# A change to a kernel

A Trainium2 kernel in raw Bass. Each change is traced through the code before it is run; then its result is given, and at the end why.

## The inputs

From the reference program:

~~~python
D_MODEL = 2048
BATCH = 1
SEQ = 256
DEPTH = 2
DEC_BATCH = 1
DEC_SEQ = 64
PAST_LEN = 256
CHUNK = 64
N_A = (DEPTH + 1) // 2
N_C = DEPTH // 2
EPS = 1e-6
RET_HEADS = 8
RET_DK = 128
RET_DV = 128
RET_WIDTH = RET_HEADS * RET_DV
POOL_WINDOWS = (2, 4, 8, 16)
POOL_GROUPS = 4
POOL_WIDTH = D_MODEL // 2
POOL_GROUP_DIM = POOL_WIDTH // POOL_GROUPS
POOL_BUF = max(POOL_WINDOWS) - 1
IN_A = 2 * RET_HEADS * RET_DK + 2 * RET_WIDTH + POOL_WIDTH
ML_HEADS = 8
ML_DK = 128
ML_DV = 256
ML_QK = ML_HEADS * ML_DK
ML_V = ML_HEADS * ML_DV
ML_CONV = 4
IN_C = 2 * ML_QK + 2 * ML_V + 2 * ML_HEADS
D_FF = 5632
FFN_CONV = 3
kernel_name = 'streaming_retention_pool_mlstm_convffn'
_drawn_inputs = setup_inputs
def setup_inputs(seed: int = 0) -> dict:
    key = jax.random.key(seed)
    ks = iter(jax.random.split(key, 40))
    nrm = lambda shape, scale: scale * jax.random.normal(next(ks), shape, jnp.float32)
    return {
        'x_prompt': nrm((BATCH, SEQ, D_MODEL), 1.0),
        'x_sample': nrm((DEC_BATCH, DEC_SEQ, D_MODEL), 1.0),
        'state_ret': nrm((N_A, DEC_BATCH, RET_HEADS, RET_DK, RET_DV), 0.3),
        'cache_pool': nrm((N_A, DEC_BATCH, POOL_BUF, POOL_WIDTH), 1.0),
        'state_mlstm_C': nrm((N_C, DEC_BATCH, ML_HEADS, ML_DK, ML_DV), 0.3),
        'state_mlstm_n': nrm((N_C, DEC_BATCH, ML_HEADS, ML_DK), 0.3),
        'state_mlstm_m': nrm((N_C, DEC_BATCH, ML_HEADS), 1.0),
        'cache_mlstm_conv': nrm((N_C, DEC_BATCH, ML_CONV - 1, 2 * ML_QK), 1.0),
        'cache_ffn_conv': nrm((DEPTH, DEC_BATCH, FFN_CONV - 1, D_FF), 1.0),
        'norm_mix': 1.0 + nrm((DEPTH, D_MODEL), 0.02),
        'norm_ffn': 1.0 + nrm((DEPTH, D_MODEL), 0.02),
        'norm_final': 1.0 + nrm((D_MODEL,), 0.02),
        'w_in_a': nrm((N_A, D_MODEL, IN_A), D_MODEL ** -0.5),
        'w_pool': nrm((N_A, POOL_GROUPS, POOL_GROUP_DIM, POOL_GROUP_DIM), POOL_GROUP_DIM ** -0.5),
        'pool_scale': 1.0 + nrm((N_A, POOL_WIDTH), 0.1),
        'w_out_a': nrm((N_A, RET_WIDTH + POOL_WIDTH, D_MODEL), (RET_WIDTH + POOL_WIDTH) ** -0.5),
        'w_in_c': nrm((N_C, D_MODEL, IN_C), D_MODEL ** -0.5),
        'conv_c_w': nrm((N_C, ML_CONV, 2 * ML_QK), 0.5),
        'conv_c_b': nrm((N_C, 2 * ML_QK), 0.01),
        'b_i': nrm((N_C, ML_HEADS), 0.1),
        'b_f': jnp.linspace(3.0, 6.0, ML_HEADS, dtype=jnp.float32)[None, :] + nrm((N_C, ML_HEADS), 0.1),
        'ml_norm': 1.0 + nrm((N_C, ML_V), 0.02),
        'w_out_c': nrm((N_C, ML_V, D_MODEL), ML_V ** -0.5),
        'w_up': nrm((DEPTH, D_MODEL, D_FF), D_MODEL ** -0.5),
        'w_gate': nrm((DEPTH, D_MODEL, D_FF), D_MODEL ** -0.5),
        'ffn_conv_w': nrm((DEPTH, FFN_CONV, D_FF), 0.6),
        'ffn_conv_b': nrm((DEPTH, D_FF), 0.01),
        'w_down': nrm((DEPTH, D_FF, D_MODEL), D_FF ** -0.5),
    }
def setup_inputs(seed=0):
    import zlib
    import numpy as np
    out = dict(_drawn_inputs(seed))
    spreads = {}
    factors = {'norm_final': 2.91, 'ml_norm': 7.11, 'ffn_conv_b': 7.157}
    for name, (base, spread) in spreads.items():
        noise = np.random.default_rng([zlib.crc32(name.encode()), seed]).standard_normal(out[name].shape)
        drawn = base * np.exp(spread * noise) if base else spread * noise
        out[name] = __import__('jax').numpy.asarray(drawn.astype(out[name].dtype))
    for name, factor in factors.items():
        out[name] = (out[name] * factor).astype(out[name].dtype)
    return out
~~~

## The kernel

This version passes the check below. Parts that the changes do not touch are left out, as marked.

~~~python
from contextlib import ExitStack, contextmanager
import numpy as np
import concourse.bass as bass
from concourse import mybir
F32 = mybir.dt.float32
F32R = mybir.dt.float32r
ALU = mybir.AluOpType
ACT = mybir.ActivationFunctionType
P = 128
D_MODEL, SEQ, DEC_SEQ, PAST_LEN = 2048, 256, 64, 256
T = SEQ + DEC_SEQ
HEADS, DK = 8, 128
RET_DV, ML_DV = 128, 256
POOL_WIDTH, POOL_GROUPS, POOL_BUF = 1024, 4, 15
ML_CONV, FFN_CONV = 4, 3
D_FF, EPS = 5632, 1e-6
KT = D_MODEL // P
FT = D_FF // P
BLOCKS = (16, 16, 12)
RING = 4
UK, UM = 4, 2
UW = UK * UM * P
WIDE_LO = 512 - T
# ... lines 24 to 26 left out
U_OUTA = U_POOL + POOL_GROUPS * 4
U_FFN0 = U_OUTA + KT // UM * 4
# ... lines 29 to 32 left out
U_OUTC = U_ML + GATE_UNITS + HEADS * 12
U_FFN1 = U_OUTC + KT // UM * 4
# ... lines 35 to 37 left out
PR_OUTA = PR_POOL + POOL_GROUPS
PR_FFN0 = PR_OUTA + KT // UM
FFN_PAIRS = FT + len(BLOCKS) * KT // UM
FFN_GROUPS = FFN_PAIRS // 2
PR_ML = PR_FFN0 + FFN_PAIRS
PR_OUTC = PR_ML + HEADS * 3
PR_FFN1 = PR_OUTC + KT // UM
# ... lines 45 to 47 left out
        self.at, self.width = {}, 0
    def add(self, name, width):
        self.at[name] = (self.width, width)
# ... lines 51 to 60 left out
CON = Layout()
# ... lines 62 to 65 left out
class Count:
    def __init__(self, sem):
        self.sem, self.base, self.n, self.i, self.per = sem, 0, 0, None, 0
    def inc(self, ins):
        ins.then_inc(self.sem, 1)
        self.n += 1
    def value(self):
        known = self.base + self.n
        return known if self.i is None else self.i * self.per + known
@contextmanager
def counted(engine, trips, per):
    for c, k in per:
        assert c.i is None
        c.base, c.n = c.base + c.n, 0
    with engine.Fori(0, trips) as i:
        for c, k in per:
            c.i, c.per = i, k
        yield i
    for c, k in per:
        assert c.n == k, (c.sem, c.n, k)
        c.base, c.n, c.i, c.per = c.base + k * trips, 0, None, 0
class Unit:
# ... lines 88 to 93 left out
    def number(self, add=0):
        return self.first + add if self.i is None else self.i * self.per + (self.first + add)
    def turn(self, scale, add):
        known = self.first // RING * scale + add
        return known if self.i is None else self.i * (self.per // RING * scale) + known
# ... lines 99 to 101 left out
def trunk_kernel(nc, x_in, weights, w_pool_in, cols_in, consts_in, ret_tables_in, ret_state_in, ml_state_in,
                 y_out, ret_out, pool_out, c_out, m_out, conv_out, ffn_out, m_scratch):
    with ExitStack() as ctx:
        def sb(name, width, dt=F32, parts=P):
            return ctx.enter_context(nc.sbuf_tensor(name, [parts, width], dt))
        def sem(name):
# ... lines 108 to 114 stand in the diff
        con = sb("con", CON.width)
        rt = sb("rt", T)
# ... lines 117 to 123 stand in the diff
        def piece(width, restart=False):
            if restart:
                used[0] = 0
            at = used[0]
            used[0] += width
            assert used[0] <= WORK, used
            return work[:, at:at + width]
        EXT = POOL_BUF + SEQ + POOL_BUF + DEC_SEQ
        SC = SEQ + P + DEC_SEQ
        w_pool = piece(2048, restart=True)
        sin_r = piece(T)
        ret_table, ret_s0 = piece(RET_TABLE), piece(RET_DV)
        heads_only = used[0]
        first_sq = work[:, heads_only + 6 * T:heads_only + 6 * T + 16 * T]
        q_t, k_pad, q_swap, k_swap, cos_r = (piece(w) for w in (T, 3 * P, T, T, T))
        v_pad, z_g, tanh_g, gate = (piece(w) for w in (3 * P, T, T, T))
        k_t, v_t = k_pad[:, 0:T], v_pad[:, 0:T]
        k_tok, v_tok = piece(3 * P), piece(3 * P)
        s_t = piece(SC)
        q_dec = piece(DEC_SEQ)
        s_new = piece(2 * RET_DV)
        o_sq, o_std, o_rs, mix = (piece(T) for _ in range(4))
        pool_ext = piece(2 * EXT)
        assert 5 * T >= 4 * EXT
        pool_a, pool_b = (work[:, heads_only + n * EXT:heads_only + (n + 2) * EXT] for n in (0, 2))
        pooled = piece(2 * T)
        pool_rows = piece(8 * 2 * POOL_BUF)
        QE = 3 + SEQ + 3 + DEC_SEQ
# ... lines 152 to 155 left out
        qk_ext = piece(2 * QE, restart=True)
        qk_pad, qk_tanh = piece(2 * QP), piece(2 * QW)
        qk = qk_pad.rearrange("p (m t) -> p m t", m=2)[:, :, 0:QW]
        conv_rows = piece(16 * 2 * 3)
        g_rows, g_pair, g_tok = piece(TP), piece(TP), piece(TP)
        num_sq, h_n, o_tanh = piece(3 * ML_DV), piece(3 * ML_DV), piece(2 * T)
        g_i, g_f, g_e, g_u, g_l, g_b = (v[:, n * T:(n + 1) * T] for v in (num_sq, h_n, o_tanh) for n in (0, 1))
        g_m = piece(8)
        m_b = piece(TP)
        late_x, dw = piece(4 * P), piece(4 * P)
        sm_t = dw
        iw_b, q_iw = piece(DEC_SEQ), piece(P)
        kw_tok = piece(TP)
        vm_pad, vm_tok = piece(2 * TP), piece(3 * VW)
        c_in, c_new = piece(VW), piece(2 * VW)
        o_z = piece(2 * T)
        floor_, floor_sq, m_std, m_rs = (piece(3) for _ in range(4))
        GE = 2 + SEQ + 2 + DEC_SEQ
        GW = GE - 2
# ... lines 175 to 181 stand in the diff
        def z_tile(t):
            return z.rearrange("p (h k t) -> p h k t", h=2, k=KT)[:, :, t, :]
        def two(ap, width=T):
            return ap.rearrange("p (m t) -> p m t", m=2)
        def tile(ap, t):
            return ap[:, bass.ds(t * T, T)]
        def tiles(ap, t):
            return ap[:, bass.ds(t * T, 2 * T)]
        def high(ap, t):
            return ap[:, bass.ds(t * 2 * T, T)]
        def low(ap, t):
            return ap[:, bass.ds(t * 2 * T + T, T)]
        def highs(ap, t):
            return two(ap[:, bass.ds(t * 2 * T, 4 * T)], 2 * T)[:, :, 0:T]
        def lows(ap, t):
            return two(ap[:, bass.ds(t * 2 * T, 4 * T)], 2 * T)[:, :, T:2 * T]
        def col(name, i=0, at=0):
            return cols[:, bass.ds(i + (COL[name] + at), 1)]
        ident, ones = con[:, CON["ident"]:CON["ident"] + P], con[:, CON["ones"]:CON["ones"] + P]
# ... lines 201 to 204 left out
        gb = ctx.enter_context(nc.psum_tensor("gb", [P, 4, 512], F32))
        ab = ctx.enter_context(nc.psum_tensor("ab", [P, 4, 512], F32))
        def bank(b, m):
            return gb[:, 2 * b + m, 0:T]
        def banks(b):
            return gb[:, 2 * b:2 * b + 2, 0:T]
        def lows_of(b):
            return gb[:, 2 * b:2 * b + 2, T:T + WIDE_LO]
        left_bank = ab[:, 1, :].rearrange("p (u c) -> p u c", u=2)
        def both(ap):
            return ap.unsqueeze(1).to_broadcast([P, 2, T])
        def sems(text):
            return [sem(name) for name in text.split()]
# ... lines 218 to 220 left out
        zeros_ready, first_a_hi, first_w_hi, first_a, first_w = sems(
            "zeros_ready first_a_hi first_w_hi first_a first_w")
        mix_loaded, cols_loaded, con_loaded, w_pool_loaded, ret_table_loaded, ret_s0_loaded, c_loaded = sems(
            "mix_loaded cols_loaded con_loaded w_pool_loaded ret_table_loaded ret_s0_loaded c_loaded")
        ret_stored, c_stored, y_stored, rows_stored = sems("ret_stored c_stored y_stored rows_stored")
        hi_ready, lo_ready, unit_used, pair_taken = sems("hi_ready lo_ready unit_used pair_taken")
        a_hi_ready, a_ready, sq_done, pool_step = sems("a_hi_ready a_ready sq_done pool_step")
        norm_sum, norm_std, rt_ready = sems("norm_sum norm_std rt_ready")
        first_squares, first_sum, last_added, last_squares, z_ready, rt_half = sems(
            "first_squares first_sum last_added last_squares z_ready rt_half")
        dve_step, = sems("dve_step")
        qk_raw, qk_ready, ret_intra, v_tok_ready, ret_state, mix_ready = sems(
            "qk_raw qk_ready ret_intra v_tok_ready ret_state mix_ready")
        ret_scores, v_turned, ret_summed, ret_sq_sum = sems("ret_scores v_turned ret_summed ret_sq_sum")
        gate_tanh, ret_sq, ret_std, mix_hi = sems("gate_tanh ret_sq ret_std mix_hi")
        b_ready, = sems("b_ready")
        pooled_ready, pool_summed, pool_hi = sems("pooled_ready pool_summed pool_hi")
        conv_ready, up_ready, f_ready, gelu_ready, up_hi = sems("conv_ready up_ready f_ready gelu_ready up_hi")
        gates_dve, gates_act, gates_turned, gates_tok = sems(
            "gates_dve gates_act gates_turned gates_tok")
        rows_in_dram, m_loaded = sems("rows_in_dram m_loaded")
        qk_conv, qk_tanh_ready, qk_silu, late_ready, iw_ready, dw_ready, ml_intra, vm_tok_ready = sems(
            "qk_conv qk_tanh_ready qk_silu late_ready iw_ready dw_ready ml_intra vm_tok_ready")
        ml_scores, vm_turned, ml_summed, num_sq_ready, ml_state, ml_var, ml_std, ml_rs = sems(
            "ml_scores vm_turned ml_summed num_sq_ready ml_state ml_var ml_std ml_rs")
# ... lines 246 to 253 stand in the diff
                down_unit, down_pair = unit0 + 4 * k, pair0 + k
                out.append((f, k, unit0, pair0, down_unit, down_pair))
                unit0, pair0, f = down_unit + KT // UM * (k // UK), down_pair + KT // UM, f + k
            return out
        block = ctx.enter_context(nc.Block())
        @block.sync
        def _(sp):
            def load(u):
                if u.i is not None or u.first >= RING:
                    sp.wait_ge(lo_ready, u.number(1 - RING))
                sp.dma_start(raw[:, u.slot * UW:(u.slot + 1) * UW],
                             weights[bass.ds(u.number(), 1)].rearrange("o p n -> p (o n)"))\
# ... lines 266 to 270 left out
            def head_row(array, h):
                return array[bass.ds(h, 1)].rearrange("o p n -> p (o n)")
# ... lines 273 to 275 left out
            for k in range(UK):
                part = slice(k * UM * P, (k + 1) * UM * P)
# ... lines 278 to 316 left out
            def load_m(h):
                sp.dma_start(m_b, m_scratch[bass.ds(h, 1)].to_broadcast([P, TP])).then_inc(m_loaded, 16)
# ... lines 319 to 342 left out
            sp.wait_ge(f_ready, FT)
# ... lines 344 to 352 left out
        def _(pool):
            step = Count(pool_step)
            def add_square(t, sem_, at):
                pool.wait_ge(pool_step, step.value())
                pool.wait_ge(sem_, at)
                pool.wait_ge(cols_loaded, 16)
                step.inc(nc.gpsimd.tensor_tensor(sq_one[:], tile(x, t), tile(x, t), ALU.mult))
                pool.wait_ge(pool_step, step.value())
                step.inc(nc.gpsimd.tensor_tensor(sq_sum[:], sq_sum[:], sq_one[:], ALU.add))
            def squares(norm, pair, pairs=KT // 2):
                if norm > 1:
                    pool.wait_ge(norm_sum, norm)
                step.inc(nc.gpsimd.memset(sq_sum[:], 0.0))
                with counted(pool, pairs, [(step, 4)]) as i:
                    for m in range(2):
                        add_square(i * 2 + m, pair_taken, i + (pair + 1))
                pool.wait_ge(pool_step, step.value())
# ... lines 370 to 375 left out
        def _(pe):
            def unit(u, kg, groups, act, b, taken=None, outs=UM):
                pe.wait_ge(lo_ready, u.number(1))
                if kg == 0 and taken is not None:
                    pe.wait_ge(pair_taken, taken)
                for m in range(outs):
                    for k in range(UK):
                        at = u.slot * UW + (k * outs + m) * P
                        hi, lo = high(act, kg * UK + k), low(act, kg * UK + k)
                        for n, (w, v) in enumerate(((w_hi, hi), (w_hi, lo), (w_lo, hi))):
                            last = nc.tensor.matmul(bank(b, m), w[:, at:at + P], v,
                                                    start=kg == k == n == 0,
                                                    stop=kg == groups - 1 and k == UK - 1 and n == 2)
                last.then_inc(unit_used, 1)
            def left_of(u, q, quads, act):
                for k in range(UK):
                    t = (q * UK + k) * 2 * T + T + WIDE_LO
                    w = w_hi[:, u.slot * UW:(u.slot + 2) * UW].rearrange("p (u k c) -> p u k c", u=2, k=UK)
# ... lines 394 to 403 stand in the diff
                if q == 0:
                    pe.wait_ge(left_saved, group)
                last = left_of(u, q, quads, act)
                if final:
                    last.then_inc(left_summed, 1)
                def high_weights(p):
                    if q == 0:
                        pe.wait_ge(pair_taken, taken + p)
                    for m in range(UM):
                        for k in range(UK):
                            at, t = u.plus(p).slot * UW + (k * UM + m) * P, (q * UK + k) * 2 * T
                            nc.tensor.matmul(gb[:, 2 * p + m, :], w_hi[:, at:at + P], act[:, t:t + 512],
                                             start=q == k == 0, stop=False)
                def low_weights(p):
                    pe.wait_ge(lo_ready, u.number(p + 1))
                    for m in range(UM):
                        for k in range(UK):
                            at, t = u.plus(p).slot * UW + (k * UM + m) * P, (q * UK + k) * 2 * T
                            last = nc.tensor.matmul(bank(p, m), w_lo[:, at:at + P], act[:, t:t + T],
                                                    start=False, stop=final and k == UK - 1)
                    last.then_inc(unit_used, 1)
# ... lines 425 to 441 stand in the diff
                return nc.tensor.matmul(out, lhs, rhs, start=start, stop=stop)
            def first_norm():
                pe.wait_ge(con_loaded, 16)
                pe.wait_ge(first_sum, 1)
                small(ab[:, 0, 0:T], ones, first_sq[:, 0:T]).then_inc(norm_sum, 1)
            def norm(k):
                pe.wait_ge(sq_done, k)
                small(ab[:, 0, 0:T], ones, sq_sum[:]).then_inc(norm_sum, 1)
            def turn(out, src, width, parts=P):
                return nc.tensor.transpose(out, src, ident[0:parts, 0:parts])
# ... lines 452 to 505 left out
            def first_unit():
                for k in range(UK):
# ... lines 508 to 515 left out
                    for m in range(UM):
                        at, hi, lo = (k * UM + m) * P, high(a, k), low(a, k)
# ... lines 518 to 552 left out
            def out_pairs(unit0, pair0, after_step, before_step):
                for kg in range(4):
                    before_step(kg)
                    unit(Unit(unit0 + kg), kg, 4, b, 0, pair0 - 1)
                    after_step(kg)
                for kg in range(4):
                    unit(Unit(unit0 + 4 + kg), kg, 4, b, 1, pair0)
                with pe.Fori(0, KT // UM // 2 - 1) as i:
                    for p in range(2):
                        for kg in range(4):
                            unit(Unit(unit0 + 8 + 4 * p + kg, i, 8), kg, 4, b, p, i * 2 + (pair0 + 1 + p))
            def after_a(kg):
                if kg == 1:
                    pool_product(3)
            def before_a(kg):
# ... lines 568 to 574 stand in the diff
                        for q in range(4):
                            pe.wait_ge(a_ready, a_base + 2 * q + 2)
                            wide_quad(Unit(u0 + 2 * q), q, 4, a, p0 - 1, group)
                            if q == 1:
                                norm(k_norm)
                        done = 1
                    with pe.Fori(0, k // 2 - done) as i:
                        for q in range(4):
                            wide_quad(Unit(u0 + 8 * done + 2 * q, i, 8), q, 4, a, i * 2 + (p0 + 2 * done - 1),
                                      i + (group + done))
                    group += k // 2
                    quads = k // UK
                    for q in range(quads):
                        pe.wait_ge(f_ready, f_base + f // 2 + 2 * q + 2)
                        wide_quad(Unit(down_u + 2 * q), q, quads, b, down_p - 1, group)
                    if quads == 4:
                        with pe.Fori(0, 3) as i:
                            for q in range(4):
                                wide_quad(Unit(down_u + 8 + 2 * q, i, 8), q, 4, b, i * 2 + (down_p + 1), i + (group + 1))
                    else:
                        for g in range(1, 4):
                            for q in range(quads):
                                wide_quad(Unit(down_u + 2 * (quads * g + q)), q, quads, b, down_p + 2 * g - 1,
                                          group + g, last and g == 3)
                    group += 4
            ffn(U_FFN0, PR_FFN0, 1, 8, 0, 0)
# ... lines 601 to 706 left out
        def _(act):
            def split(u):
# ... lines 709 to 714 left out
                nc.scalar.activation(w_hi[:, at:at + UW], raw[:, at:at + UW], ACT.Copy).then_inc(hi_ready, 1)
            def a_upper(p, weight, sem_, at):
                act.wait_ge(sem_, at)
                act.wait_ge(mix_loaded if weight == "mix0" else cols_loaded, 16)
# ... lines 719 to 737 left out
            def ret_mix(h):
                act.wait_ge(mix_ready, h + 1)
                act.wait_ge(cols_loaded, 16)
                nc.scalar.activation(high(b, h), mix, ACT.Copy).then_inc(mix_hi, 1)
# ... lines 742 to 805 left out
            def out_pairs(unit0, pair0, weight, extra):
                for kg in range(4):
                    split(Unit(unit0 + AHEAD + kg))
                    extra(kg)
                with act.Fori(0, KT // UM - 1) as i:
                    for kg in range(4):
                        split(Unit(unit0 + AHEAD + 4 + kg, i, 4))
                        if kg == 1:
                            a_upper(i, weight, pair_taken, i + (pair0 + 1))
# ... lines 815 to 817 left out
            out_pairs(U_OUTA, PR_OUTA, "ffn0", extra_a)
# ... lines 819 to 821 left out
            def ffn_upper(g, t):
                act.wait_ge(up_ready, g + 1)
                act.wait_ge(cols_loaded, 16)
                nc.scalar.activation(highs(b, t), two(up), ACT.Copy).then_inc(up_hi, 1)
            def z_of(p):
                for m in range(2):
                    last = nc.scalar.activation(z_tile(p * 2 + m), two(tile(x, p * 2 + m), HALF), ACT.Copy,
                                                scale=col("final", p * 2, m))
# ... lines 830 to 836 stand in the diff
                    for j in range(8):
                        split(Unit(u0 + AHEAD + j))
                        if j == 1 and n == 0:
                            a_upper(KT // UM - 1, weight, pair_taken, p0)
                        if j == 3 and n == 0:
                            norm(k_norm)
                        if j == 6:
                            save_left(group)
                    with act.Fori(0, k // 2 - 1) as i:
                        for j in range(8):
# ... lines 847 to 851 left out
                            if j == 6:
                                save_left(i + (group + 1))
                    group += k // 2
                    quads = k // UK
                    final = n == len(BLOCKS) - 1
                    for j in range(2 * quads):
# ... lines 858 to 862 left out
                        if j == 2 * quads - 2:
                            save_left(group)
                    if quads == 4:
                        assert not final
                        with act.Fori(0, 3) as i:
                            for j in range(8):
                                split(Unit(down_u + AHEAD + 8 + j, i, 8))
                                if j == 6:
                                    save_left(i + (group + 1))
# ... lines 872 to 887 left out
                else:
                    act.wait_ge(pair_taken, down_p + KT // UM - 1)
# ... lines 890 to 908 left out
            def qk_tanh_of(h):
                act.wait_ge(qk_conv, h + 1)
                nc.scalar.activation(two(qk_tanh, QW), qk, ACT.Tanh, scale=0.5).then_inc(qk_tanh_ready, 1)
# ... lines 912 to 989 left out
            z_of(KT // UM - 1)
            norm(4)
        @block.vector
        def _(dve):
            step = Count(dve_step)
            V = nc.vector
            def own():
                dve.wait_ge(dve_step, step.value())
            def split(u):
# ... lines 999 to 1002 left out
                if u.i is None and U_GATES <= u.first < U_GATES + GATE_UNITS:
# ... lines 1004 to 1008 left out
            def a_lower(p, weight, ready):
                dve.wait_ge(a_hi_ready, ready)
                for m in range(2):
                    t = p * 2 + m
                    last = V.scalar_tensor_tensor(low(a, t), tile(x, t), col(weight, p * 2, m),
                                                  high(a, t).bitcast(F32), ALU.mult, ALU.subtract)
                last.then_inc(a_ready, 1)
            def norm(k):
                dve.wait_ge(norm_std, k + 1)
                V.reciprocal(rt[:], std[:]).then_inc(rt_ready, 1)
# ... lines 1019 to 1024 stand in the diff
                own()
                V.tensor_tensor(two(tiles(x, p * 2))[:, :, 0:WIDE_LO], lows_of(b),
                                two(tiles(x, p * 2))[:, :, 0:WIDE_LO], ALU.add).then_inc(pair_taken, 1)
                dve.wait_ge(pair_taken, taken)
            def add_to_x(p, b, units, taken):
                used(units)
                V.tensor_tensor(two(tiles(x, p * 2)), banks(b), two(tiles(x, p * 2)), ALU.add)\
                    .then_inc(pair_taken, 1)
                dve.wait_ge(pair_taken, taken)
            half = slice(0, P // 2), slice(P // 2, P)
            def ret_rotated(h, units, cos, sin):
                used(units)
                for dst, swap, m in ((q_t, q_swap, 0), (k_t, k_swap, 1)):
                    V.tensor_tensor(dst, bank(0, m), cos, ALU.mult)
# ... lines 1039 to 1051 left out
            def first_qk_scaled():
                dve.wait_ge(qk_raw, 1)
                V.tensor_tensor(q_t, q_t, rt[:], ALU.mult)
                V.tensor_tensor(k_t, k_t, rt[:], ALU.mult).then_inc(qk_ready, 1)
# ... lines 1056 to 1067 left out
            def ret_tail(h, j, stored=True):
                if j == 0:
                    used(h * 8 + 8)
                    V.tensor_tensor(v_t, bank(1, 0), rt[:], ALU.mult)
                    V.tensor_tensor(z_g, bank(1, 1), rt[:], ALU.mult).then_inc(pair_taken, 1)
# ... lines 1073 to 1098 left out
            def pool_steps(j, units):
# ... lines 1100 to 1104 left out
                ext, dst, other = two(pool_ext, EXT), two(pool_a, EXT), two(pool_b, EXT)
                s0 = POOL_BUF + SEQ + POOL_BUF
                src = banks(b)
# ... lines 1108 to 1119 left out
                src, width = ext, EXT
                for level in range(j + 1):
# ... lines 1122 to 1126 left out
                    src, dst, other = dst, other, dst
# ... lines 1128 to 1135 left out
                V.scalar_tensor_tensor(two(pooled)[:, :, SEQ:T], src[:, :, d0:d0 + DEC_SEQ], 1.0 / w,
                                       ext[:, :, s0:EXT], ALU.mult, ALU.subtract).then_inc(pooled_ready, 1)
# ... lines 1138 to 1143 left out
            def first_part(k):
# ... lines 1145 to 1154 left out
                at = slice(k * UM * P, (k + 1) * UM * P)
# ... lines 1156 to 1172 left out
            step.inc(V.tensor_tensor(first_sq[:, 0:w], first_sq[:, 0:w], first_sq[:, w:2 * w], ALU.add))
            own()
# ... lines 1175 to 1177 left out
            for w in (4 * T, 2 * T):
                step.inc(V.tensor_tensor(first_sq[:, 0:w], first_sq[:, 0:w], first_sq[:, w:2 * w], ALU.add))
                own()
            V.tensor_tensor(first_sq[:, 0:T], first_sq[:, 0:T], first_sq[:, T:2 * T], ALU.add).then_inc(first_sum, 1)
            split(Unit(10))
            for j in range(8):
                split(Unit(8 + AHEAD + j))
                if j == 0:
# ... lines 1186 to 1192 stand in the diff
                if j == 1:
                    ret_tail(0, 0)
                if j == 2:
                    ret_weigh(0)
                if j == 3:
                    ret_tail(0, 2)
                if j == 4:
                    ret_tail(0, 3, stored=False)
                if j == 5:
                    own()
# ... lines 1203 to 1208 left out
            with counted(dve, HEADS - 2, [(step, 2)]) as i:
# ... lines 1210 to 1223 left out
            def out_pairs(unit0, pair0, weight, a_base, before, extra):
                for kg in range(4):
                    before(kg)
                    split(Unit(unit0 + AHEAD + kg))
                    extra(kg)
                with dve.Fori(0, 3) as i:
                    for p in range(2):
                        for kg in range(4):
                            split(Unit(unit0 + AHEAD + 4 + 4 * p + kg, i, 8))
                            if kg == 0:
                                add_to_x(i * 2 + p, p, i * 8 + (unit0 + 4 + 4 * p), i * 2 + (pair0 + 1 + p))
                            if kg == 2:
                                a_lower(i * 2 + p, weight, i * 2 + (a_base + 1 + p))
                for kg in range(4):
                    split(Unit(unit0 + AHEAD + 28 + kg))
                    if kg == 0:
                        add_to_x(6, 0, unit0 + 28, pair0 + 7)
                    if kg == 2:
                        a_lower(6, weight, a_base + 7)
# ... lines 1243 to 1245 left out
                if kg == 2:
                    pool_lower(3)
            out_pairs(U_OUTA, PR_OUTA, "ffn0", 8, lambda kg: None, extra_a)
            def ffn_gate(layer, t, units, taken):
                ext = two(g_ext, GE)
                s0 = 2 + SEQ + 2
# ... lines 1252 to 1267 stand in the diff
                rows = ffn_rows[:, bass.ds(t * 4 + layer * FT * 4, 8)].rearrange("p (m g t) -> p m g t", m=2, g=2)
                for n in range(FFN_CONV):
                    for m in range(2):
                        w = col(f"ffn_w{layer}", t * 3, m * FFN_CONV + n)
                        if n == 0:
                            ins = V.tensor_scalar(conv[:, m, :], ext[:, m, 0:GW], w, col(f"ffn_b{layer}", t, m),
                                                  ALU.mult, ALU.add)
                        else:
                            if m == 0:
                                own()
                            ins = V.scalar_tensor_tensor(conv[:, m, :], ext[:, m, n:n + GW], w, conv[:, m, :],
                                                         ALU.mult, ALU.add)
                    if n < FFN_CONV - 1:
                        step.inc(ins)
                        src = ext[:, :, SEQ:SEQ + 2] if n == 0 else ext[:, :, GE - 2:GE]
                        V.tensor_scalar(rows[:, :, n, :], src, 1.0, None, ALU.mult)
                ins.then_inc(conv_ready, 1)
            def ffn_up(g, units, taken):
# ... lines 1286 to 1296 stand in the diff
                act_ = two(g_act, GW)
                V.tensor_tensor(two(up)[:, :, 0:SEQ], two(up)[:, :, 0:SEQ], act_[:, :, 0:SEQ], ALU.mult)
                V.tensor_tensor(two(up)[:, :, SEQ:T], two(up)[:, :, SEQ:T], act_[:, :, SEQ + 2:GW], ALU.mult)\
                    .then_inc(up_ready, 1)
# ... lines 1301 to 1307 stand in the diff
                    for j in range(8):
                        if j == 0 and n == 0:
                            add_to_x(KT // UM - 1, 1, u0, p0)
                        elif j == 0:
# ... lines 1312 to 1317 stand in the diff
                        if j == 3 and n == 0:
                            norm(k_norm)
                    with counted(dve, k // 2 - 1, [(step, 3)]) as i:
                        for j in range(8):
                            if j == 0:
                                ffn_up(i + g, i * 8 + (u0 + 8), i * 2 + (p0 + 2))
                            if j == 7:
# ... lines 1325 to 1338 stand in the diff
                            add_wide_to_x(0, 0, down_u + 2 * quads - 1, down_p + 1)
                        if j == 3:
                            ffn_lower(g + k // 2 - 1, k - 2)
                        split(Unit(down_u + AHEAD + j))
                        if j == 0:
                            ffn_conv(layer, f + k - 2, g + k // 2 - 1)
# ... lines 1345 to 1360 stand in the diff
                                    add_wide_to_x(2 * m, 0, down_u + 2 * quads * (m + 1) - 1, down_p + 2 * m + 1)
# ... lines 1362 to 1368 stand in the diff
            def gates(j):
                if j == 0:
                    used(U_GATES + GATE_UNITS)
                    V.tensor_tensor(g_i[H8, :], ab[H8, 1, 0:T], rt[H8, :], ALU.mult)
                    V.tensor_tensor(g_u[H8, :], ab[64:64 + HEADS, 1, 0:T], rt[64:64 + HEADS, :], ALU.mult)
                    V.tensor_tensor(g_f[H8, :], ab[32:32 + HEADS, 1, 0:T], rt[32:32 + HEADS, :], ALU.mult)
                    step.inc(V.tensor_tensor(g_l[H8, :], ab[96:96 + HEADS, 1, 0:T], rt[96:96 + HEADS, :], ALU.mult))
                    own()
                    V.scalar_tensor_tensor(g_i[H8, :], g_i[H8, :], cols[H8, COL["b_i"]:COL["b_i"] + 1], g_u[H8, :],
                                           ALU.add, ALU.add)
                    step.inc(V.scalar_tensor_tensor(g_f[H8, :], g_f[H8, :], cols[H8, COL["b_f"]:COL["b_f"] + 1],
                                                    g_l[H8, :], ALU.add, ALU.add))
                    own()
                    V.scalar_tensor_tensor(g_e[H8, :], g_f[H8, :], -1.0, g_f[H8, :], ALU.mult, ALU.max)\
                        .then_inc(gates_dve, 1)
                if j == 1:
# ... lines 1385 to 1388 left out
                    step.inc(V.reciprocal(g_e[H8, :], g_b[H8, :]))
                    own()
                    step.inc(V.tensor_tensor(g_u[H8, :], g_u[H8, :], g_e[H8, :], ALU.mult))
                if j == 2:
                    dve.wait_ge(gates_act, 2)
                    own()
                    step.inc(V.tensor_tensor(g_l[H8, :], g_l[H8, :], g_u[H8, :], ALU.subtract))
                    own()
                    step.inc(V.scalar_tensor_tensor(g_f[H8, :], g_f[H8, :], 0.0, g_l[H8, :], ALU.min,
                                                    ALU.subtract))
                    own()
# ... lines 1400 to 1419 left out
            def ml_qk(h, units, b):
                used(units)
                ext, z = two(qk_ext, QE), qk
                s0 = 3 + SEQ + 3
# ... lines 1424 to 1430 left out
                for n in range(ML_CONV):
                    for m in range(2):
# ... lines 1433 to 1436 left out
                        else:
                            if m == 0:
                                own()
                            ins = V.scalar_tensor_tensor(z[:, m, :], ext[:, m, n:n + QW], w, z[:, m, :],
# ... lines 1441 to 1443 left out
                    if n < 2:
                        src = ext[:, :, SEQ:SEQ + 3] if n == 0 else ext[:, :, QE - 3:QE]
                        V.tensor_scalar(rows[:, :, n, :], src, 1.0, None, ALU.mult)
                ins.then_inc(qk_conv, 1)
            def ml_silu(h):
                dve.wait_ge(qk_conv, h + 1)
                dve.wait_ge(qk_tanh_ready, h + 1)
                V.scalar_tensor_tensor(qk, two(qk_tanh, QW), 1.0, qk, ALU.add, ALU.mult).then_inc(qk_silu, 1)
# ... lines 1452 to 1468 left out
            def ml_v(h, units, b):
                used(units)
                V.tensor_tensor(two(vm_pad, TP)[:, :, 0:T], banks(b), both(rt[:]), ALU.mult).then_inc(pair_taken, 1)
# ... lines 1472 to 1503 left out
            def ml_o(h, units, b):
                used(units)
                V.tensor_tensor(two(o_z), banks(b), both(rt[:]), ALU.mult).then_inc(pair_taken, 1)
# ... lines 1507 to 1588 left out
            with counted(dve, HEADS // 2 - 1, [(step, 16)]) as i:
# ... lines 1590 to 1593 left out
                        if j == 0:
                            ml_o(i * 2 + (1 + d), first, 1 - d)
                        ml_tail(i * 2 + (1 + d), j)
                        ml_steps(i * 2 + (2 + d), j, first, d)
            def extra_c(kg):
                if kg == 0:
# ... lines 1600 to 1606 stand in the diff
            own()
            for m in range(2):
                t = x[:, (KT - 2 + m) * T:(KT - 2 + m) * T + WIDE_LO]
                V.tensor_tensor(t, lows_of(1)[:, m, :], t, ALU.add).then_inc(last_added, 1)
            dve.wait_ge(norm_std, 5)
            dve.wait_ge(z_ready, KT // UM)
            for tokens in range(2):
                at = slice(tokens * HALF, (tokens + 1) * HALF)
                V.reciprocal(rt[:, at], std[:, at]).then_inc(rt_half, 1)
                dve.wait_ge(rt_half, tokens + 1)
                for half in range(2):
                    y = y_piece(z, 2 * tokens + half).rearrange("p (k t) -> p k t", k=KT // 2)
                    V.tensor_tensor(y, y, rt[:, at].unsqueeze(1).to_broadcast([P, KT // 2, HALF]), ALU.mult)\
                        .then_inc(y_ready, 1)
    return nc
def shape_constants():
# ... lines 1623 to 1629 left out
        at, width = CON.at[name]
# ... lines 1631 to 1635 left out
    put("ident", np.eye(P))
# ... lines 1637 to 1655 left out
def kernel(**inputs):
# ... lines 1657 to 1681 left out
    for layer, at in ((0, U_FFN0), (1, U_FFN1)):
        f = 0
        for k in BLOCKS:
            rows = slice(f * P, (f + k) * P)
            gate, up = (units_of(a[n][layer][:, rows]).reshape(k // 2, 4, P, UW) for n in ("w_gate", "w_up"))
# ... lines 1687 to 1704 left out
        at, width = COL.at[name]
        cols[0:rows, at:at + width] = v.reshape(rows, width)
    for layer in range(2):
# ... lines 1708 to 1742 left out
    ffn = got["out_ffn"].reshape(P, 2, FT, 2, 2)
# ... lines 1744 to 1753 left out
~~~

## The check

Each version is built for the chip and then run in the instruction-level simulator with its race detector on. The run must end, and the outputs must be finite and agree with the reference within bounds. A version can fail by a data race, a semaphore race, a deadlock, NaN or inf, wrong values, a read of memory that it has not written, or a refusal by the build. The simulator fills memory that was never written with NaN and refuses most reads of bytes that still belong to an earlier tile.

## Change 1, to the kernel above

~~~diff
--- before.py
+++ after.py
@@ -108,7 +108,6 @@
             return ctx.enter_context(nc.semaphore(name))
         x = sb("x", KT * T)
         a, b = sb("a", KT * 2 * T, F32R), sb("b", KT * 2 * T, F32R)
-        left, ident_r = sb("left", 4 * P, F32R), sb("ident_r", P, F32R)
         raw = sb("raw", RING * UW)
         w_hi, w_lo = sb("w_hi", RING * UW, F32R), sb("w_lo", RING * UW, F32R)
         cols = sb("cols", COL.width)
@@ -117,7 +116,7 @@
         sq_sum, sq_one = sb("sq_sum", T), sb("sq_one", T)
         std = sb("std", T)
         ffn_rows = sb("ffn_rows", 2 * FT * 4)
-        WORK = 10600
+        WORK = 11240
         work = sb("work", WORK)
         used = [0]
         HALF = T // 2
@@ -175,7 +174,8 @@
         g_ext = piece(2 * GE, restart=True)
         g_conv, g_act = piece(2 * GW), piece(2 * GW)
         up = piece(2 * T)
-        low_part = piece(2 * WIDE_LO)
+        low_part = piece(2 * T)
+        left, left_t = piece(4 * P), piece(4 * P)
         sq_last, z = piece(2 * T), piece(KT * T)
         def y_piece(ap, g):
             return ap[:, g * KT // 2 * HALF:(g + 1) * KT // 2 * HALF]
@@ -246,8 +246,8 @@
         h_ready, h_turned, o_tanh_ready, ml_y, ml_y_hi, ml_b_ready = sems(
             "h_ready h_turned o_tanh_ready ml_y ml_y_hi ml_b_ready")
         y_ready, = sems("y_ready")
-        gate_scaled, ident_ready, left_summed, left_saved = sems(
-            "gate_scaled ident_ready left_summed left_saved")
+        gate_scaled, left_summed, left_saved, left_turned = sems(
+            "gate_scaled left_summed left_saved left_turned")
         def ffn_blocks(unit0, pair0):
             out, f = [], 0
             for k in BLOCKS:
@@ -394,10 +394,6 @@
                     last = nc.tensor.matmul(left_bank, act[:, t:t + P], w[:, :, k, :], start=q == k == 0,
                                             stop=q == quads - 1 and k == UK - 1)
                 return last
-            def turn_left(p):
-                for m in range(UM):
-                    nc.tensor.matmul(gb[:, 2 * p + m, WIDE_LO:T], left[:, (2 * p + m) * P:(2 * p + m + 1) * P],
-                                     ident_r[:], start=False, stop=False)
             def wide_quad(u, q, quads, act, taken, group, apart=False):
                 final = q == quads - 1
                 pe.wait_ge(hi_ready, u.number(2))
@@ -425,17 +421,10 @@
                 if apart and final:
                     for p in range(2):
                         high_weights(p)
-                        if p == 0:
-                            pe.wait_ge(left_saved, group + 1)
-                        turn_left(p)
                         low_weights(p)
                     return
                 for p in range(2):
                     high_weights(p)
-                if final:
-                    pe.wait_ge(left_saved, group + 1)
-                    for p in range(2):
-                        turn_left(p)
                 for p in range(2):
                     low_weights(p)
             def small(out, lhs, rhs, start=True, stop=True):
@@ -568,7 +557,6 @@
                 pe.wait_ge(b_ready, 4 * kg + 4)
             out_pairs(U_OUTA, PR_OUTA, after_a, before_a)
             def ffn(unit0, pair0, k_norm, a_base, f_base, group, last=False):
-                pe.wait_ge(ident_ready, 1)
                 for n, (f, k, u0, p0, down_u, down_p) in enumerate(ffn_blocks(unit0, pair0)):
                     done = 0
                     if n == 0:
@@ -830,7 +818,8 @@
                 last.then_inc(z_ready, 1)
             def save_left(group):
                 act.wait_ge(left_summed, group + 1)
-                nc.scalar.activation(left[:], ab[:, 1, :], ACT.Copy).then_inc(left_saved, 1)
+                act.wait_ge(left_turned, group)
+                nc.scalar.activation(left, ab[:, 1, :], ACT.Copy).then_inc(left_saved, 1)
             def ffn(unit0, pair0, k_norm, g0, weight, next_weight, group):
                 for n, (f, k, u0, p0, down_u, down_p) in enumerate(ffn_blocks(unit0, pair0)):
                     g = g0 + f // 2
@@ -1019,6 +1008,19 @@
                 dve.wait_ge(rt_ready, k + 1)
             def used(u_last):
                 dve.wait_ge(unit_used, u_last)
+            def turn_left(group, p=None):
+                dve.wait_ge(left_saved, group + 1)
+                own()
+                src, dst = (v.rearrange("p (m b t) -> p m b t", m=4, b=4) for v in (left, left_t))
+                for tokens in range(4):
+                    for feats in range(4):
+                        last = V.transpose(dst[feats * 32:(feats + 1) * 32, :, tokens, :],
+                                           src[tokens * 32:(tokens + 1) * 32, :, feats, :])
+                last.then_inc(left_turned, 1)
+                dve.wait_ge(left_turned, group + 1)
+                if p is not None:
+                    at = x[:, bass.ds(p * 2 * T, 4 * T)].rearrange("p (m t) -> p m t", m=4)[:, :, WIDE_LO:T]
+                    step.inc(V.tensor_tensor(at, at, left_t.rearrange("p (m t) -> p m t", m=4), ALU.add))
             def add_wide_to_x(p, b, units, taken):
                 used(units)
                 step.inc(V.tensor_tensor(two(tiles(x, p * 2)), banks(b), two(tiles(x, p * 2)), ALU.add))
@@ -1186,7 +1188,6 @@
                     norm(0)
                     V.memset(two(pool_ext, EXT)[:, :, 0:POOL_BUF], 0.0)
                     V.memset(v_pad[:, T:3 * P], 0.0)
-                    V.tensor_copy(ident_r[:], ident).then_inc(ident_ready, 1)
                     first_qk_scaled()
                     V.tensor_tensor(cos_r, con[:, CON["cos"]:CON["cos"] + T], rt[:], ALU.mult)
                     step.inc(V.tensor_tensor(sin_r, con[:, CON["sin"]:CON["sin"] + T], rt[:], ALU.mult))
@@ -1252,16 +1253,17 @@
                 V.tensor_scalar(ext[:, :, 2 + SEQ:s0],
                                 cols[:, bass.ds(t * 2 + COL[f"ffn_hist{layer}"], 4)]
                                 .rearrange("p (m t) -> p m t", m=2), 1.0, None, ALU.mult)
+                r, lo = both(rt[:]), two(low_part)
+                own()
+                V.tensor_tensor(lo[:, :, WIDE_LO:T], two(left_t[:, 0:2 * P], P), r[:, :, WIDE_LO:T], ALU.mult)
                 used(units)
-                r = both(rt[:])
-                own()
-                V.tensor_tensor(two(low_part, WIDE_LO), lows_of(0), r[:, :, 0:WIDE_LO], ALU.mult)
+                V.tensor_tensor(lo[:, :, 0:WIDE_LO], lows_of(0), r[:, :, 0:WIDE_LO], ALU.mult)
                 V.tensor_tensor(ext[:, :, 2:2 + SEQ], banks(0)[:, :, 0:SEQ], r[:, :, 0:SEQ], ALU.mult)
                 V.tensor_tensor(ext[:, :, s0:GE], banks(0)[:, :, SEQ:T], r[:, :, SEQ:T], ALU.mult)\
                     .then_inc(pair_taken, 1)
                 dve.wait_ge(pair_taken, taken)
-                V.tensor_tensor(ext[:, :, 2:2 + WIDE_LO], ext[:, :, 2:2 + WIDE_LO], two(low_part, WIDE_LO), ALU.add)\
-                    .then_inc(gate_scaled, 1)
+                V.tensor_tensor(ext[:, :, 2:2 + SEQ], ext[:, :, 2:2 + SEQ], lo[:, :, 0:SEQ], ALU.add)
+                V.tensor_tensor(ext[:, :, s0:GE], ext[:, :, s0:GE], lo[:, :, SEQ:T], ALU.add).then_inc(gate_scaled, 1)
             def ffn_conv(layer, t, g):
                 dve.wait_ge(gate_scaled, g + 1)
                 ext, conv = two(g_ext, GE), two(g_conv, GW)
@@ -1286,11 +1288,12 @@
                 used(units)
                 dve.wait_ge(gate_scaled, g + 1)
                 r = both(rt[:])
-                V.tensor_tensor(two(low_part, WIDE_LO), lows_of(1), r[:, :, 0:WIDE_LO], ALU.mult)
+                lo = two(low_part)
+                V.tensor_tensor(lo[:, :, 0:WIDE_LO], lows_of(1), r[:, :, 0:WIDE_LO], ALU.mult)
+                V.tensor_tensor(lo[:, :, WIDE_LO:T], two(left_t[:, 2 * P:4 * P], P), r[:, :, WIDE_LO:T], ALU.mult)
                 V.tensor_tensor(two(up), banks(1), r, ALU.mult).then_inc(pair_taken, 1)
                 dve.wait_ge(pair_taken, taken)
-                step.inc(V.tensor_tensor(two(up)[:, :, 0:WIDE_LO], two(up)[:, :, 0:WIDE_LO], two(low_part, WIDE_LO),
-                                         ALU.add))
+                step.inc(V.tensor_tensor(up, up, low_part, ALU.add))
             def ffn_product(g):
                 dve.wait_ge(gelu_ready, g + 1)
                 own()
@@ -1301,7 +1304,7 @@
             def ffn_lower(g, t):
                 dve.wait_ge(up_hi, g + 1)
                 V.tensor_tensor(lows(b, t), two(up), highs(b, t).bitcast(F32), ALU.subtract).then_inc(f_ready, 1)
-            def ffn(layer, unit0, pair0, k_norm, g0, weight, next_weight, a_base):
+            def ffn(layer, unit0, pair0, k_norm, g0, weight, next_weight, a_base, group):
                 V.memset(two(g_ext, GE)[:, :, 0:2], 0.0)
                 for n, (f, k, u0, p0, down_u, down_p) in enumerate(ffn_blocks(unit0, pair0)):
                     g = g0 + f // 2
@@ -1312,6 +1315,8 @@
                             add_wide_to_x(KT // UM - 1, 1, u0, p0)
                         if j == 7:
                             ffn_gate(layer, f, u0 + 7, p0 + 1)
+                        if j == 6:
+                            turn_left(group)
                         split(Unit(u0 + AHEAD + j))
                         if j == 2 and n == 0:
                             a_lower(KT // UM - 1, weight, a_base)
@@ -1325,14 +1330,18 @@
                                 ffn_gate(layer, i * 2 + (f + 2), i * 8 + (u0 + 15), i * 2 + (p0 + 3))
                             if j == 3:
                                 ffn_lower(i + g, i * 2)
+                            if j == 6:
+                                turn_left(i + (group + 1))
                             split(Unit(u0 + AHEAD + 8 + j, i, 8))
                             if j == 0:
                                 ffn_conv(layer, i * 2 + f, i + g)
                             if j == 1:
                                 ffn_product(i + g)
+                    group += k // 2
                     quads = k // UK
-                    final = n == len(BLOCKS) - 1
                     for j in range(2 * quads):
+                        if j == 2 * quads - 2:
+                            turn_left(group, 0)
                         if j == 0:
                             ffn_up(g + k // 2 - 1, down_u, down_p)
                         if j == 2 * quads - 1:
@@ -1345,16 +1354,20 @@
                         if j == 1:
                             ffn_product(g + k // 2 - 1)
                     if quads == 4:
-                        with counted(dve, 3, [(step, 2)]) as i:
+                        with counted(dve, 3, [(step, 3)]) as i:
                             for j in range(8):
                                 if j == 0:
                                     add_wide_to_x(i * 2 + 1, 1, i * 8 + (down_u + 8), i * 2 + (down_p + 2))
                                 if j == 7:
                                     add_wide_to_x(i * 2 + 2, 0, i * 8 + (down_u + 15), i * 2 + (down_p + 3))
+                                if j == 6:
+                                    turn_left(i + (group + 1), i * 2 + 2)
                                 split(Unit(down_u + AHEAD + 8 + j, i, 8))
                     else:
                         for m in range(1, 4):
                             for j in range(2 * quads):
+                                if j == 2 * quads - 2:
+                                    turn_left(group + m, 2 * m)
                                 if j == 0:
                                     add_wide_to_x(2 * m - 1, 1, down_u + 2 * quads * m, down_p + 2 * m)
                                 if j == 2 * quads - 1:
@@ -1362,7 +1375,8 @@
                                 split(Unit(down_u + AHEAD + 2 * quads * m + j))
                                 if j in (2, 3) and next_weight:
                                     a_lower(2 * m - 4 + j, next_weight, a_base + 2 * m - 3 + j)
-            ffn(0, U_FFN0, PR_FFN0, 1, 0, "ffn0", "mix1", 16)
+                    group += 4
+            ffn(0, U_FFN0, PR_FFN0, 1, 0, "ffn0", "mix1", 16, 0)
             H8 = slice(0, HEADS)
             C_S = 0.25 * DK ** -0.5
             ends = slice(SEQ - 1, T, DEC_SEQ)
@@ -1600,7 +1614,7 @@
                     ml_o(HEADS - 1, U_OUTC, 1)
                 ml_tail(HEADS - 1, kg)
             out_pairs(U_OUTC, PR_OUTC, "ffn1", 24, lambda kg: None, extra_c)
-            ffn(1, U_FFN1, PR_FFN1, 3, FT // 2, "ffn1", None, 32)
+            ffn(1, U_FFN1, PR_FFN1, 3, FT // 2, "ffn1", None, 32, FFN_GROUPS)
             used(UNITS)
             for m in range(2):
                 step.inc(V.tensor_tensor(tile(x, KT - 2 + m), bank(1, m), tile(x, KT - 2 + m), ALU.add))
~~~

### Trace

1. Hunks in order.
 - Allocation: `left` and `ident_r` (F32R) go. WORK becomes 11240, `low_part` becomes 2*T, and `left`, `left_t` become F32 pieces of `work`.
 - Semaphores: `ident_ready` goes, `left_turned` comes.
 - PE: `turn_left` is removed, with its waits on `left_saved` and `ident_ready`.
 - ACT: `save_left` waits on `left_turned`.
 - DVE: new `turn_left(group, p)`, with 16 block transposes and, when p is given, an add into `x`. The `ident_r` copy goes.
 - DVE: `ffn_gate` and `ffn_up` read `left_t` and use a full-width `low_part`.
 - DVE: `ffn` takes `group`, calls `turn_left`, and its second down loop counts 3 steps per trip.

2. Space. T=320, WIDE_LO=192, GE=324, GW=322. The ffn pieces are 648+1288+640+640+1024+640+5120 = 10000 words, under 11240. WORK grows by 640, exactly what the two removed tensors held (512+128). This closes.

3. Does the block transpose give the right layout? `left` is token by (unit, m, feature). `src` is viewed as p, m=4, b=4, t=32; one call takes [32, 4, 32] at token block `tokens`, feature block `feats`, and writes feature partitions, token columns. The Trainium skill on the Vector engine says its transpose works on 32×32 blocks, and the loop covers all 4×4 of them. Thus `left_t[f, m*128+token]` holds the value, gate or first pair in 0:256, up or second pair in 256:512. The differing quadrants are one input against the output, not two inputs. The layout closes.

4. Arithmetic. PE still puts high products in columns 0:320 of each bank and low products for tokens 0..191 in columns 320:512. Tokens 192..319 now come from `left_t`. `ffn_gate` fills `lo[192:320]` and `lo[0:192]`, scales the high part, waits on `pair_taken`, and adds `lo[0:256]` and `lo[256:320]` to the two ext regions. Only the later add increments `gate_scaled`. `ffn_up` adds the full `low_part` after its `pair_taken` wait. For the down product, `at` selects tiles 2p..2p+3, columns 192:320. Values agree.

5. Is `left` or `left_t` overwritten early? `save_left(0)` waits `left_turned>=0`; group 1 waits for 1, a middle group g for g, so each overwrite follows the previous transposition. DVE waits `left_saved>=group+1`. Transposes of the next group overwrite `left_t` after `ffn_up`'s read, which precedes its `pair_taken` wait, or after the x add, which `own()` covers. `left_t` is first read at j=7, after the j=6 `left_turned` wait. This closes.

6. Does the lost PE wait on `left_saved` expose `ab` bank 1? Within ffn, `if q == 0: pe.wait_ge(left_saved, group)` remains. After layer 0 ends, the DVE `turn_left` wait on `left_saved` precedes the remaining `add_wide_to_x` and `a_lower` work whose `a_ready` feeds later products. The mixer's exact PE waits are left out. Nothing printed contradicts this order.

7. Deadlock? `split(Unit(10))` directly before `split(Unit(8 + AHEAD + j))` at j=0 implies AHEAD 3. At DVE j=6 units through u0+8 are split; PE needs only hi of u0+6, u0+7 and lo through u0+5 to reach the last `left_of`. ACT's split of u0+9 needs slot u0+5 used, also reached. With quads=3, at j=4 units through down_u+6 are split and PE needs 4 and 5. No cycle appears.

8. Step counts. The second down loop has two `add_wide_to_x`, one step each, and one `turn_left` with p, one step: 3 per trip, matching `(step, 3)`. In the gate loop p is None and no step is added.

9. New x add: `step.inc(V.tensor_tensor(at, at, left_t..., ALU.add))` writes x. Is it complete before the next DVE read of x? First block, quads=4: j=6 runs `turn_left(group, 0)`, writing columns 192:320 of tiles 0..3, then `split(Unit(down_u + 9))`. At j=7 `add_wide_to_x(0, 0, ...)` runs `used(units)` and at once `x += banks(0)` over all 320 columns of tiles 0 and 1. Its `own()` stands after that add, before the lows add.

10. Does `used` carry the order? It waits `unit_used >= down_u+7`, so PE has finished unit down_u+6. PE needed lo of that unit, split by DVE at j=3, before the x add. The only split after the add is unit down_u+9, which PE does not need. `hi_ready` for it depends on loads needing lo of down_u+5, also earlier. So no printed wait reaches the x add through another engine. The inside of DVE `split` is partly left out, and no `own()` shows there.

11. Does an intervening DVE op excuse it? The Trainium skill on the Vector engine warns that the drain does not make a same-engine read-after-write safe and that a semaphore is treated as needed; it also reports that one intervening op removed the stale read in measurement. That removes the likely wrong value, not the missing ordering. The kernel itself puts `own()` or a named wait between dependent DVE operations, also across a split: `ffn_conv` waits `gate_scaled` after the split that follows `ffn_gate`.

12. Other trips. Middle: i=1, j=6 adds to pairs 4 and 5, j=7 reads pair 4; the same gap. Last block, quads=3, m=3: j=4 adds to pairs 6 and 7, j=5 reads pair 6; the same gap. The second pair of each group is safe, since the `own()` inside the first `add_wide_to_x` waits for the step.

13. Weighing. Layout, values, space, counts and slot handshakes close. The unordered pair is the write of x in `turn_left` and the read and write of x in the first instruction of `add_wide_to_x`, in program order on DVE with no wait that covers the first. It occurs on every down group. The forecast is a data race report on x; a pass remains possible if the detector accepts DVE queue order here or the hidden part of `split` waits.

Verdict before the run: it fails with a data race (chance of passing: 24 in 100).

### Result

The version failed with a data race.

~~~text
RaceCondition: Single-core race (core 0)
READ(x) without proper synchronization with prior op WRITE(x) which is DVE instruction #814, but this READ is only synchronized with DVE instructions through #813.
Prior Instruction I-11187 : DVE TensorTensor wait:S[left_turned]>=9 out=[dt.float32@x_set+192:[[5120, 128], [320, 4], [1, 128]]] in=[dt.float32@x_set+192:[[5120, 128], [320, 4], [1, 128]], dt.float32@work_set+3728:[[11240, 128], [1, 512]]] op=AluOpType.add  update:S[dve_step]++1
Current Instruction I-11191 : DVE TensorTensor wait:S[unit_used]>=183 out=[dt.float32@x_set:[[5120, 128], [1, 640]]] in=[dt.float32@gb_set:[[2048, 128], [512, 2], [1, 320]], dt.float32@x_set:[[5120, 128], [1, 640]]] op=AluOpType.add  update:S[dve_step]++1
~~~

## Trying a fix

Step 9 found this fault. WRITE(x), DVE #814, is the add over `at` in `turn_left`; I-11191 is the first add of `add_wide_to_x`, waiting only for `unit_used` >= 183. It needs `own()` first; there it also covers both later down loops of step 12.

~~~diff
--- before.py
+++ after.py
@@ -1024,4 +1024,5 @@
             def add_wide_to_x(p, b, units, taken):
                 used(units)
+                own()
                 step.inc(V.tensor_tensor(two(tiles(x, p * 2)), banks(b), two(tiles(x, p * 2)), ALU.add))
                 own()
~~~

The add in `turn_left` increments `dve_step`, and the new `own()` waits for that count before `x` is read, at every call. It adds no increment, so the counts of 3 per trip stand, and it waits only for earlier DVE work, so no cycle arises. The remaining risk is a fault that the race hid: the layout of the block transposes, or `left` and `left_t` in `work` over mixer pieces in layer 1. Chance of passing: 82 in 100.

The patched version passed the check.

The run confirms that an `own()` ahead of the first add removes the race report and that the layout and the reuse of `work`, which the forecast left open, pass in the simulator; the patched version was not run on a chip. The patch cures the fault and gives up no part of the change. At the calls with j == 0 the wait adds nothing new. An `own()` right after the `step.inc` in `turn_left` would also do.

## Why change 1 failed

The rule is that queue order on DVE does not make a same-engine read-after-write safe; the message applies it, and the Trainium skill on the Vector engine states it. Before the change PE's `turn_left` summed these columns in PSUM, so no such earlier DVE write to `x` existed. That page also measured that one intervening DVE op removes the stale read. In the reported pair the split comes between, so harm on a chip is unclear there.

The trace in hindsight. The verdict was right. Steps 9 and 10 decided it: they found the pair of instructions and that `used(units)` cannot cover the write. Step 8's count of three steps per trip agrees with the printed lines. Step 6 rested on left-out mixer waits, and step 10 on the partly hidden DVE `split`; the result settles the second, since no hidden wait there ordered the write. The patched version supports the closed doubts on layout, space, `left` reuse and deadlock in the simulator only. The trace named no second fault, and none showed.

To carry over. When a DVE instruction writes a buffer that a later DVE instruction reads, as when an accumulation moves from PE into a DVE add, check that the reader waits before its first access for something ordered after that write. The write's own increment serves; another engine's semaphore serves only if its increment is itself ordered after the write, and an `own()` placed after the access comes too late.
